# A change to a kernel

A Trainium2 kernel in Tile. Each change is traced through the code before it is run; then its result is given, and at the end why.

## The inputs

From the reference program:

~~~python
D_MODEL = 1024
BATCH = 1
SEQ = 512
DEPTH = 1
DEC_BATCH = 1
DEC_SEQ = 64
PAST_LEN = 1024
CHUNK = 64
EPS = 1e-6
D_FF = 4096
SSD_HEADS = 16
SSD_HEAD_DIM = 64
SSD_WIDTH = SSD_HEADS * SSD_HEAD_DIM
SSD_GROUPS = 4
SSD_STATE = 128
SSD_CONV = 4
SSD_CONV_DIM = SSD_WIDTH + 2 * SSD_GROUPS * SSD_STATE
ATT_HEADS = 8
ATT_HEAD_DIM = 64
ATT_WIDTH = ATT_HEADS * ATT_HEAD_DIM
ATT_LEFT_CHUNKS = 8
ATT_PAST = ATT_LEFT_CHUNKS * CHUNK
REL_CLIP = 128
MLSTM_HEADS = 4
MLSTM_HEAD_DIM = 128
MLSTM_WIDTH = MLSTM_HEADS * MLSTM_HEAD_DIM
IN_SIZES = (SSD_WIDTH, SSD_CONV_DIM, SSD_HEADS,
            ATT_WIDTH, ATT_WIDTH, ATT_WIDTH,
            MLSTM_WIDTH, MLSTM_WIDTH, MLSTM_WIDTH, MLSTM_WIDTH, MLSTM_HEADS, MLSTM_HEADS,
            3 * D_MODEL)
IN_DIM = sum(IN_SIZES)
kernel_name = "hybrid_streaming_ssd_band_mlstm_step"
~~~

The reference program's inputs, by name, type and shape:

~~~text
x_prompt: float32 [1, 512, 1024]
x_sample: float32 [1, 64, 1024]
cache_attn_k: float32 [1, 1, 512, 8, 64]
cache_attn_v: float32 [1, 1, 512, 8, 64]
state_ssd: float32 [1, 1, 16, 64, 128]
state_ssd_conv: float32 [1, 1, 3, 2048]
state_mlstm_c: float32 [1, 1, 4, 128, 128]
state_mlstm_n: float32 [1, 1, 4, 128]
state_mlstm_m: float32 [1, 1, 4]
norm_ffn1: float32 [1, 1024]
w_ffn1_in: float32 [1, 1024, 8192]
w_ffn1_out: float32 [1, 4096, 1024]
norm_mix: float32 [1, 1024]
w_in: float32 [1, 1024, 9752]
ssd_conv_w: float32 [1, 4, 2048]
ssd_conv_b: float32 [1, 2048]
ssd_dt_bias: float32 [1, 16]
ssd_a_log: float32 [1, 16]
ssd_d: float32 [1, 16]
ssd_norm: float32 [1, 1024]
attn_rel_bias: float32 [1, 257, 8]
mlstm_gate_bias: float32 [1, 8]
mlstm_norm: float32 [1, 512]
w_proj_ssd: float32 [1, 1024, 1024]
w_proj_attn: float32 [1, 512, 1024]
w_proj_mlstm: float32 [1, 512, 1024]
w_out: float32 [1, 1024, 1024]
norm_ffn2: float32 [1, 1024]
w_ffn2_in: float32 [1, 1024, 8192]
w_ffn2_out: float32 [1, 4096, 1024]
final_norm: float32 [1024]
~~~

## The kernel

This version passes the check below. Parts that the changes do not touch are left out, as marked.

~~~python
from collections import deque
from contextlib import ExitStack, contextmanager, nullcontext
from functools import partial
import numpy as np
import concourse.bass as bass
import concourse.tile as tile
from concourse import mybir
from concourse.masks import make_identity
F32 = mybir.dt.float32
F32R = mybir.dt.float32r
AF = mybir.ActivationFunctionType
ALU = mybir.AluOpType
AX = mybir.AxisListType
T = 576
TP = 512
HALVES = ((0, 256), (256, 320))
CH = [(0, 128), (128, 128), (256, 128), (384, 128), (512, 64)]
NB = 51
NS = 123
FH = 288
NPLAIN = 4
BUFS = {"g": 9, "t": 5, "P": 4, "Q": 2, "bias": 2}
FBUFS = {"P": 5, "g": 5, "s": 3}
WBUFS = {"wr": 5, "wx": 4, "wy": 2, "ph": 6, "pl": 6}
PBUFS = {"s": 2, "x": 2, "v": 1}
NWARM = 14
AHEAD = 5
EVAC = 300
NGATES = {10: 0, 11: 4}
STAY = (8, 9, 10, 11)
ORDER = [(c[0], int(c[1])) for c in "a0 a1 m0 s0 a2 a3 s1 m1 s2 m2 s3 m3".split()]
TC = {"schedule_with_timeline_sim": True}
C_G1, C_GM, C_GS, C_G2, C_GF = 0, 8, 16, 24, 32
C_D = 40
C_CW = 48
C_CB = 112
C_ML = 128
C_GB = 132
C_AL = 183
C_M0 = 134
C_CS = 135
C_N = 203
O_Z, O_X, O_B, O_C, O_DT = 0, 1024, 2048, 2560, 3072
O_AQ, O_AK, O_AV = 3088, 3600, 4112
O_MQ, O_MK, O_MV, O_MO, O_MI, O_MF = 4624, 5136, 5648, 6160, 6672, 6676
O_GS, O_GA, O_GM = 6680, 7704, 8728
class Rows(list):
    def __getitem__(self, at):
        p, k, t = at
        return super().__getitem__(k)[p, t]
class Hybrid:
    def __init__(self, ctx, tc, I, O):
        self.tc, self.nc, self.I, self.O = tc, tc.nc, I, O
        self.op = None
        self.stay = {}
        self.plan = []
        self.splan = []
        self.ahead = {}
        self.pin = {}
        self.b_i = 0
        self.jobs, self.gap, self.side = deque(), 0, iter(())
        nc = self.nc
        self.const = ctx.enter_context(tc.tile_pool(name="const", bufs=1))
        self.dram = ctx.enter_context(tc.tile_pool(name="scr", bufs=1, space=bass.MemoryType.DRAM))
        c = self.const
        self.R1 = c.tile([128, 8, T], F32, name="R1")
        self.rs = c.tile([128, T], F32, name="rs")
        self.small = ctx.enter_context(tc.tile_pool(name="small", bufs=8, reuse_waits="tile"))
        self.wt = ctx.enter_context(tc.tile_pool(name="wt", bufs=1, reuse_waits="tile"))
        self.xs = self.dram.tile([128, 8, T], F32, name="xs")
        self.ys = [self.dram.tile([128, T], F32, name=f"ys{i}") for i in range(16)]
        self.gs = [self.dram.tile([128, T], F32, name=f"gs{i}") for i in range(24)]
        self.scr = self.dram.tile([24, T], F32, name="scr_rows")
    @contextmanager
    def pools(self, name, **which):
        with ExitStack() as s:
            for n, kw in which.items():
                kw = kw or {}
                setattr(self, n, s.enter_context(self.tc.tile_pool(name=name + n, bufs=1, reuse_waits="tile", **kw)))
            yield
    PS = dict(space=bass.MemoryType.PSUM)
    def operand_tiles(self, pool):
        TG, ops = {}, {}
        for group in ((self.T_X1,), (self.T_X4,), (self.T_X3, self.T_A11), (self.T_A22,), (self.T_A21, self.T_X2)):
            n = len(group)
            hl = [pool.tile([128, n, 4, FH], F32R, name=f"T{p}{n}{group[0]}") for p in "HL"]
            TG[group[0]] = hl
            for i, t in enumerate(group):
                ops[t] = [v[:, i, :, :] for v in hl]
        return TG, ops
    def pair_of(self, pool, shape, names):
        return [pool.tile(shape, F32R, name=n) for n in names]
    @contextmanager
    def ffn_phase(self, name):
        with self.wide(name), self.pools(name, tp=None, wp=None):
            self.mixer = False
            self.TG, self.T = self.operand_tiles(self.tp)
            self.hidden = ExitStack()
            self.hidden_tiles(name)
            yield
            self.hidden.close()
    @contextmanager
    def wide(self, name):
        with self.pools(name, acc=self.PS, psp=self.PS):
            self.pbufs = {"x": 2}
            self.banks, self.bank_i = 6, 0
            yield
    def hidden_tiles(self, name):
        self.hidden.close()
        self.hidden.enter_context(self.pools(name, yp=dict(side="right"), qp=dict(side="right")))
        self.sqp = self.qp, {"na": 1, "sq": 2}
        self.YH, self.YL = self.pair_of(self.yp, [128, 8, T], ("YH", "YL"))
    def t(self, tag, shape=(128, T)):
        pool = self.gp if tag == "g" else self.fp
        return pool.tile(list(shape), F32, name=tag, tag=tag, bufs=BUFS[tag])
    def P(self, shape=(128, T)):
        pool, bufs = (self.fp, BUFS["P"]) if self.mixer else (self.wp, FBUFS["P"])
        return pool.tile(list(shape), F32, name="P", tag="P", bufs=bufs)
    def Q(self, shape=(128, 5, 128)):
        return self.fp.tile(list(shape), F32, name="Q", tag="Q", bufs=BUFS["Q"])
    def unit(self, shape, tag, bufs):
        return self.fp.tile(list(shape), F32, name=tag, tag=tag, bufs=bufs)
    def b(self, step, r0):
        i = 2 + self.b_i % 2 * 3
        self.b_i += 1
        self.nc.scalar.dma_start(self.R1[:, i:i + 2, :], self.rows(r0, 128, step))
        return [self.R1[:, i + j, :] for j in range(3)]
    def bank(self):
        i = self.bank_i % self.banks
        self.bank_i += 1
        return self.acc.tile([128, 512], F32, name="acc", tag=f"acc{i}", bufs=1)
    def half_bank(self, i):
        return self.acc.tile([128, 512], F32, name="acc", tag=f"acc{i}", bufs=1)[:, :FH]
    def ps(self, tag):
        return self.psp.tile([128, 512], F32, name="ps_" + tag, tag=tag, bufs=self.pbufs[tag])
    def squares(self, tag):
        pool, bufs = self.sqp
        if pool is self.op:
            return self.op.tile([128, T], F32, name=bufs[tag], tag=bufs[tag], bufs=2)[:, :320]
        if pool is self.wp:
            o = self.ring("wr") if tag == "na" else pool.tile([128, T], F32, name="g", tag="g", bufs=FBUFS["g"])
            return o[:, :320]
        return pool.tile([128, 320], F32, name=tag, tag=tag, bufs=bufs[tag])
    def sm(self):
        return self.small.tile([128, 8], F32, name="sm", tag="sm")
    def setup(self):
        nc, c = self.nc, self.const
        self.cst = c.tile([128, C_N], F32, name="cst")
        self.ones = c.tile([128, 128], F32, name="ones")
        nc.gpsimd.memset(self.ones, 1.0)
        self.mhalf = c.tile([128, 1], F32, name="mhalf")
# ... lines 152 to 156 left out
        self.ident = c.tile([128, 128], F32, name="ident")
        make_identity(nc, self.ident)
        self.mask = c.tile([128, 128], F32, name="mask")
        nc.gpsimd.affine_select(out=self.mask, in_=self.ones, compare_op=ALU.is_ge, fill=0.0,
                                base=0, pattern=[[1, 128]], channel_multiplier=-1)
        self.zero = c.tile([128, 3], F32, name="zero")
        nc.gpsimd.memset(self.zero, 0.0)
    def weights(self, desc):
        nc = self.nc
        if desc in self.ahead:
            return self.ahead.pop(desc)
        i = len(self.plan)
        self.plan.append(desc)
        out = []
        for c in range(0, 1024, 512):
            w = self.ring("wr")
            nc.sync.dma_start(w, self.I["wblk"][i][:, c:c + 512])
            out.append(self.parts(w))
        return out
    def ring(self, tag, dt=F32, shape=(128, 512)):
        pool = self.gp if tag == "wy" else self.wt
        return pool.tile(list(shape), dt, name=tag, tag=tag, bufs=WBUFS[tag])
    def parts(self, src):
        n = src.shape[1]
        return self.split(src, self.ring("ph", F32R)[:, :n], self.ring("pl", F32R)[:, :n])
    def col(self, name, n0):
        return (name, 0, 1024, n0, 128), [(0, 128, 8)]
    def matmuls(self, ps, h, parts, c0, step, nk, xh, xl, k0):
        nc = self.nc
        a, n = HALVES[h]
        for k in range(nk):
            o = k * step + c0
            hi, lo = parts[o // 512]
            wsl = slice(o % 512, o % 512 + 128)
            for i, (wt, xx) in enumerate(((hi, xh), (hi, xl), (lo, xh))):
                nc.tensor.matmul(ps[:, :n], wt[:, wsl], xx[:, k0 + k, a:a + n],
                                 start=(k == 0 and i == 0), stop=(k == nk - 1 and i == 2))
    def gemm(self, tiles, xh, xl, k0=0, half_major=False, order=(0, 1)):
# ... lines 195 to 207 left out
        for desc, outs in tiles:
            wt = self.weights(desc)
            for c0, evac in outs:
                for h in range(2):
# ... lines 212 to 214 left out
                    evac(h, ps[:, :n], slice(a, a + n))
    def split(self, src, hi, lo):
        self.nc.scalar.copy(hi, src)
        self.nc.vector.tensor_tensor(lo, src, hi.bitcast(F32), op=ALU.subtract)
        return hi, lo
    def sumsq(self, x, k, h, acc, first=None):
        nc = self.nc
        a, n = HALVES[h]
        if first is True or first is None and k == 0:
            nc.scalar.activation(acc[:, :n], x[:, k, a:a + n], AF.Square)
            return
        sq = self.squares("sq")
        nc.scalar.activation(sq[:, :n], x[:, k, a:a + n], AF.Square)
        nc.vector.tensor_tensor(acc[:, :n], acc[:, :n], sq[:, :n], op=ALU.add)
    def rsqrt(self, r, src, m, scale, eps=1e-6):
        nc = self.nc
        first = nc.vector.tensor_scalar(r[:, :m], src, scale, eps, op0=ALU.mult, op1=ALU.add)
        second = nc.gpsimd.tensor_tensor(r[:, :m], r[:, :m], self.mhalf.broadcast_to([128, m]), op=ALU.pow)
        return first.ins, second.ins
    def total(self, sqs, n, pt):
        for c in range((n + 127) // 128):
            L = min(128, n - c * 128)
            for i, sq in enumerate(sqs):
                last = self.nc.tensor.matmul(pt[:L, c:c + 1], sq[:, c * 128:c * 128 + L], self.ones[:, 0:1],
                                             start=(i == 0), stop=(i == len(sqs) - 1))
        return last.ins
    def spread(self, pt, n):
# ... lines 242 to 248 left out
        ps = self.ps("x")
        for c in range((n + 127) // 128):
            L = min(128, n - c * 128)
            nc.tensor.matmul(ps[:, c * 128:c * 128 + L], r[:L, c:c + 1].broadcast_to([L, 128]), self.ident[:L, :L],
                             start=True, stop=True)
        return ps, first
    def scaled(self, x, g0, hi, lo, k, sl, tile=False):
        nc = self.nc
        g = self.cst[:, g0 + k:g0 + k + 1]
        x = x if tile else x[:, k, sl]
        nc.scalar.activation(hi[:, k, sl], x, AF.Copy, scale=g)
        nc.vector.scalar_tensor_tensor(lo[:, k, sl], x, g, hi[:, k, sl].bitcast(F32),
                                       op0=ALU.mult, op1=ALU.subtract)
    def norm(self, x, g0, hi, lo):
        nc = self.nc
        with self.tc.high_priority(offset=1500):
            for h, (a, n) in enumerate(HALVES):
                sl = slice(a, a + n)
                acc = self.squares("na")
                for k in range(8):
                    self.scaled(x, g0, hi, lo, k, sl)
                    self.sumsq(x, k, h, acc)
                pt = self.ps("x")
                self.total([acc], n, pt)
                nc.scalar.copy(self.rs[:, sl], self.spread(pt, n)[0][:, :n])
    def norm_first(self, x, g0, hi, lo, pin):
        nc, tc = self.nc, self.tc
        after = []
        for h, (a, n) in enumerate(HALVES):
            sl = slice(a, a + n)
            sq = self.s0.tile([128, 8, n], F32, name="sq0", tag=f"sq{h}")
# ... lines 280 to 296 left out
        with self.tc.high_priority(offset=1500):
# ... lines 298 to 338 left out
    def operands(self, x, g0, kk):
        nc = self.nc
        put = lambda src, t: self.split(src, *(v[:, :, kk, :] for v in self.TG[t]))
        buf = lambda tag: self.op.tile([128, 2, FH], F32, name=tag, tag=tag, bufs=2)
# ... lines 343 to 348 left out
        d1 = buf("xd")
        nc.vector.tensor_tensor(d1, b1, b2[:, 1:2, :].broadcast_to([128, 2, FH]), op=ALU.subtract)
        put(d1, self.T_X3)
        d2 = buf("xd")
# ... lines 353 to 359 left out
    def fetch_sums(self, desc):
        nc = self.nc
        i = len(self.splan)
        self.splan.append(desc)
        w = desc[4] * 128
        src = self.I["sblk"][i].rearrange("p (q c) -> p q c", q=4)[:, :, :w]
        x12 = self.ring("wx", shape=(128, 2, 512))[:, :, :w]
        nc.sync.dma_start(x12, src[:, 0:2, :])
        return {"x12": x12, "src": src}, lambda: nc.gpsimd.dma_start(x12, src[:, 1:3, :], accum_op=ALU.add)
    def fetch(self, raw):
        for q in (2, 3, 0) if self.mixer else (0, 2, 3):
            raw[q] = self.ring("wr")[:, :raw["src"].shape[2]]
            self.nc.sync.dma_start(raw[q], raw["src"][:, q, :])
    def operand(self, raw, t):
        x12 = raw["x12"]
        add = lambda o, one, two: self.nc.gpsimd.tensor_tensor(o, one, two, op=ALU.add)
        if not self.mixer:
            if t in (self.T_X3, self.T_X4):
                add(x12[:, 0, :], x12[:, 0, :], raw[2 if t == self.T_X3 else 3])
            x3 = x4 = x12[:, 0, :]
        else:
            if t in (self.T_X3, self.T_X4) and "x3" not in raw:
                raw["x3"], raw["x4"] = self.ring("wy"), self.ring("wy")
                add(raw["x3"], x12[:, 0, :], raw[2])
                add(raw["x4"], raw["x3"], raw[3])
            x3, x4 = raw.get("x3"), raw.get("x4")
        return self.parts({self.T_X1: x12[:, 0, :], self.T_X2: x12[:, 1, :], self.T_X3: x3, self.T_X4: x4,
                           self.T_A11: raw[0], self.T_A22: raw[2], self.T_A21: raw[3]}[t])
    def stream(self, seq, order, banks):
        uses = [(n - d, t) for n in range(len(seq) + 1) for d, t in order if 0 <= n - d < len(seq)]
        raw, ops, st, begin = {}, {}, {}, {}
        def make(n, t):
            for m in range(n, min(n + 3, len(seq))):
                if m not in raw:
                    raw[m], begin[m] = self.fetch_sums(seq[m][0])
                if m in begin and (m < n + 2 or t == self.T_X3):
                    begin.pop(m)()
                if m < n + 2 and 0 not in raw[m]:
                    self.fetch(raw[m])
            ops[n, t] = self.operand(raw[n], t)
        for i, (n, t) in enumerate(uses):
            for u in uses[(i + AHEAD if i else 0):i + AHEAD + 1]:
                make(*u)
            _, moving, on = seq[n]
            o = st.setdefault(n, {})
            first = t in (self.T_X1, self.T_X4, self.T_A11)
            if first:
                o[t] = self.half_bank(banks(n)[t])
            ps = o[{self.T_X4: self.T_X4, self.T_A21: self.T_X4, self.T_A11: self.T_A11}.get(t, self.T_X1)]
            self.product(ps, ops.pop((n, t)), moving[t], first)
            with nullcontext() if self.mixer else self.tc.high_priority(offset=EVAC):
                on(t, ps)
            if t == self.T_X2:
                del raw[n], st[n]
    def pairs(self, seq):
        nc = self.nc
        order = ((0, self.T_X1), (0, self.T_A11), (1, self.T_A22), (0, self.T_X4), (0, self.T_X3), (1, self.T_X2),
                 (0, self.T_A21))
        H = (slice(0, FH), slice(FH, T))
        def tmp(ps, scale):
            o = self.gp.tile([128, FH], F32, name="uv", tag="uv", bufs=4)
            with self.tc.high_priority(offset=EVAC):
                nc.scalar.activation(o, ps, AF.Copy, scale=scale)
            return o
        def emit(ps, scale, other=None, op=None):
            def go(dst, a=0, b=FH, func=None):
                with self.tc.high_priority(offset=EVAC):
                    if other is None:
                        nc.scalar.activation(dst, ps[:, a:b], func or AF.Copy, scale=scale)
                        return
                    nc.vector.scalar_tensor_tensor(dst, ps[:, a:b], scale, other[:, a:b], op0=ALU.mult, op1=op)
                if func:
                    nc.scalar.activation(dst, dst, func)
            return go
        def pair(tiles, done):
            ((name, c1), s1, put1), ((_, c2), s2, put2) = tiles
            o = {}
            def on(t, ps):
                if t == self.T_X1:
                    o["v"] = tmp(ps, s1)
                elif t == self.T_X4:
                    o["m6"] = tmp(ps, s2)
                elif t == self.T_A11:
                    put1(1, H[1], emit(ps, s1, o["v"], ALU.add))
                elif t == self.T_X3:
                    o["u"] = tmp(ps, s2)
                elif t == self.T_A21:
                    put2(1, H[1], emit(ps, s2, o["u"], ALU.subtract))
                elif t == self.T_A22:
                    put2(0, H[0], emit(ps, -s2, o["m6"], ALU.add))
                else:
                    put1(0, H[0], emit(ps, s1))
                    if done:
                        done()
            return (name, 0, c1, c2, 4), self.T, on
        self.stream([pair(*p) for p in seq], order, lambda n: {self.T_X1: n % 2, self.T_X4: 2, self.T_A11: 2})
    def tick(self):
        next(self.side, None)
        if self.gap:
            self.gap -= 1
        while not self.gap and self.jobs:
            gap = next(self.jobs[0], None)
            if gap is None:
                self.jobs.popleft()
            else:
                self.gap = gap
    def drain(self):
        for _ in self.side:
            pass
        for job in self.jobs:
            for _ in job:
                pass
        self.jobs.clear()
    def plain(self, tiles, half_major=False):
        def evac(scale, put):
            def go(h, ps, sl):
                def emit(dst, a=0, b=None, func=None):
                    b = ps.shape[1] if b is None else b
                    self.nc.vector.scalar_tensor_tensor(dst, ps[:, a:b], scale, self.rs[:, sl.start + a:sl.start + b],
                                                        op0=ALU.mult, op1=ALU.mult)
                    if func:
                        self.nc.scalar.activation(dst, dst, func)
                put(h, sl, emit)
            return go
        self.gemm([((name, 0, 1024, c, 128), [(0, evac(scale, put))]) for (name, c), scale, put in tiles],
                  self.XH, self.XL, half_major=half_major)
    def product(self, ps, ops, moving, start):
        self.tick()
        hi, lo = ops
        th, tl = moving
        nk = hi.shape[1] // 128
        for kk in range(nk):
            wsl = slice(kk * 128, (kk + 1) * 128)
            for i, (wt, xx) in enumerate(((hi, th), (hi, tl), (lo, th))):
                self.nc.tensor.matmul(ps, wt[:, wsl], xx[:, kk, :], start=(start and kk == 0 and i == 0),
                                      stop=(kk == nk - 1 and i == 2), skip_group_check=True)
    def swiglu(self, done):
        nc = self.nc
        s = {}
        def on(t, ps):
            if t == self.T_X1:
                s["g"] = self.wp.tile([128, 2, FH], F32, name="g", tag="g", bufs=FBUFS["g"])
                nc.scalar.copy(s["g"][:, 1, :], ps)
            elif t == self.T_A11:
                nc.vector.tensor_tensor(s["g"][:, 1, :], ps, s["g"][:, 1, :], op=ALU.add)
            elif t in (self.T_X3, self.T_X4):
                s[t] = self.P((128, FH))
                nc.scalar.copy(s[t], ps)
            elif t == self.T_A22:
                a = s[self.T_X4]
                nc.vector.tensor_tensor(a, a, ps, op=ALU.subtract)
                nc.scalar.activation(a, a, AF.Silu)
            elif t == self.T_A21:
                a = s[self.T_X3]
                nc.vector.tensor_tensor(a, ps, a, op=ALU.subtract)
                nc.scalar.activation(a, a, AF.Silu)
                nc.gpsimd.tensor_tensor(s["g"][:, 1, :], s["g"][:, 1, :], a, op=ALU.mult)
            else:
                nc.vector.tensor_tensor(s["g"][:, 0, :], ps, s[self.T_X4], op=ALU.mult)
                done(s["g"])
        return on
    def residual(self, x, m, done):
        parts = {self.T_X1: (0, 1, 0.5), self.T_A11: (0, 1, 0.5), self.T_X3: (1, 1, -0.5), self.T_X4: (1, 0, 0.5),
                 self.T_A22: (1, 0, -0.5), self.T_A21: (1, 1, 0.5), self.T_X2: (0, 0, 0.5)}
        def on(t, ps):
            e, h, scale = parts[t]
            o = x[:, 2 * m + e, h * FH:(h + 1) * FH]
            self.nc.vector.scalar_tensor_tensor(o, ps, scale, o, op0=ALU.mult, op1=ALU.add)
            if t == self.T_X2 and done:
                done()
        return on
    def hidden_operands(self, kk, b1, b2):
        nc = self.nc
        put = lambda src, t: self.split(src, *(v[:, kk, :] for v in self.T2[t]))
        sub = lambda o, one, two: nc.vector.tensor_tensor(o, one, two, op=ALU.subtract)
        (b11, b12), (b21, b22) = ((b[:, 0, :], b[:, 1, :]) for b in (b1, b2))
        put(b22, self.T_X1)
        yield 1
        for t, b in ((self.T_A11, b12), (self.T_X3, b11)):
            d = self.P((128, FH))
            sub(d, b, b22)
            put(d, t)
            yield 1
        put(b11, self.T_X4)
        yield 1
        for t, one, two in ((self.T_A22, b22, b21), (self.T_A21, b12, b11), (self.T_X2, b21, b11)):
            sub(one, one, two)
            put(one, t)
            yield 1
    def rest(self, k, h):
        return [v[:, 3, :] for v in self.T2[(self.T_X1, self.T_A11, self.T_X4, self.T_A22)[2 * k + h]]]
    def hidden_parts(self, k, g):
        for h in range(2):
            self.split(g[:, h, :], *self.rest(k, h))
            yield 1
    def ffn(self, x, g0, win, wout, name, last=(0, 1)):
        nc = self.nc
        rs = self.rs
        def evac_a(box):
            def go(h, ps, sl):
                s = self.op.tile([128, 320], F32, name="s", tag="s", bufs=FBUFS["s"])
                n = ps.shape[1]
                nc.vector.tensor_tensor(s[:, :n], ps, rs[:, sl], op=ALU.mult)
                nc.scalar.activation(s[:, :n], s[:, :n], AF.Silu)
                nc.gpsimd.tensor_tensor(s[:, :n], s[:, :n], rs[:, sl], op=ALU.mult)
                box[h] = s
            return go
        def evac_b(box):
            def go(h, ps, sl):
                n = ps.shape[1]
                if h == 0:
                    box["g"] = self.wp.tile([128, 2, FH], F32, name="g", tag="g", bufs=FBUFS["g"])
                g = box["g"].rearrange("p h t -> p (h t)")
                nc.vector.tensor_tensor(g[:, sl], ps, box[h][:, :n], op=ALU.mult)
            return go
        def evac_o(ot):
            def go(h, ps, sl):
                nc.vector.scalar_tensor_tensor(x[:, ot, sl], ps, 0.5, x[:, ot, sl], op0=ALU.mult, op1=ALU.add)
            return go
        def at(c, j):
            return (8 * c + (j if c == 3 and j > 5 else j % 2 * (3 if c == 3 else 4) + j // 2)) * 128
        boxes = [{} for _ in range(NPLAIN)]
        tiles = []
        for j, box in enumerate(boxes):
            tiles.append(((win, 0, 1024, at(0, j), 128), [(0, evac_a(box))]))
            tiles.append(((win, 0, 1024, 4096 + at(0, j), 128), [(0, evac_b(box))]))
        with self.pools(name, op=None):
            self.gemm(tiles[:3], self.YH, self.YL, half_major=True)
# ... lines 588 to 591 left out
        def second_tiles():
            self.hidden.close()
            self.hidden.enter_context(self.pools(name, yp=dict(side="right")))
            _, self.T2 = self.operand_tiles(self.yp)
        second_tiles()
        got, free = {}, [True]
        def flush():
            if not free[0]:
                return
            for c, j in sorted(got):
                if c == 3 and j > 5:
                    self.jobs.append(self.hidden_parts(j - 6, got.pop((c, j))))
                elif j % 2 == 0 and (c, j + 1) in got:
                    self.jobs.append(self.hidden_operands(j // 2, got.pop((c, j)), got.pop((c, j + 1))))
                    if j == 6:
                        free[0] = False
        def unit(c, j):
            def done(g):
                got[c, j] = g
                flush()
            return (win, 0, 4096 + at(c, j), at(c, j), 4), self.T, self.swiglu(done)
        def out(c, m):
            def done():
                free[0] = True
                flush()
            return ((wout, 1024 * c, 256 * m, 256 * m + 128, 3 if c == 3 else 4), self.T2,
                    self.residual(x, m, done if m == 3 else None))
        for j, box in enumerate(boxes):
            got[0, j] = box["g"]
        flush()
        seq = [unit(0, j) for j in range(NPLAIN, 8)]
        for c in range(1, 4):
            seq += [unit(c, j) for j in range(2)] + [out(c - 1, m) for m in range(4)] + [unit(c, j) for j in range(2, 8)]
        seq += [out(3, m) for m in range(4)]
        order = ((0, self.T_X1), (1, self.T_A22), (0, self.T_A11), (1, self.T_A21), (0, self.T_X3), (1, self.T_X2),
                 (0, self.T_X4))
        self.stream(seq, order, lambda n: {self.T_X1: n % 3, self.T_A11: 3, self.T_X4: 4 + n % 2})
        self.drain()
        wt = {}
        for n, halves in [(n, (0, 1)) for n in range(6)] + [(n, (h,)) for h in last for n in (6, 7)]:
            m = n // 4
            if m not in wt:
                wt[m] = self.weights((wout, 3840, 256, m * 512, 512))
            for h in halves:
                ps = self.bank()[:, :FH]
                for k, (hi, lo) in enumerate(wt[m]):
                    th, tl = self.rest(k, h)
                    wsl = slice(n % 4 * 128, n % 4 * 128 + 128)
                    for i, (w, t) in enumerate(((hi, th), (hi, tl), (lo, th))):
                        nc.tensor.matmul(ps, w[:, wsl], t, start=(k == 0 and i == 0), stop=(k == 1 and i == 2))
                evac_o(n)(h, ps, slice(h * FH, (h + 1) * FH))
        self.sqp = self.wp, None
    def gates(self, pre):
        nc, TM = self.nc, self.TM
        view = lambda i, w: self.R1[:, i, 0:5 * w].rearrange("p (c w) -> p c w", w=w)
        X, u, d, p, q = view(1, 24), view(2, 20), view(3, 20), view(4, 20), view(5, 20)
        nc.gpsimd.memset(X[64:128, 4, :], 0.0)
        ps = self.ps("x")
        for c, (a, n) in enumerate(CH):
            nc.tensor.transpose(ps[:n, c * 24:(c + 1) * 24], pre[0:24, a:a + n], self.ident[0:24, 0:24])
        nc.vector.tensor_copy(X[:, 0:4, :], ps[:, 0:96].rearrange("p (c w) -> p c w", w=24))
        nc.vector.tensor_copy(X[:64, 4, :], ps[:64, 96:120])
        yield
        S = X[:, :, 0:20]
# ... lines 656 to 677 left out
        ps = self.ps("x")
# ... lines 679 to 685 left out
        ps, ps2 = self.ps("x"), self.ps("s")
# ... lines 687 to 689 left out
        for dst, r, m in ((b, 96, 4), (g, 64, 4), (RT, 32, 16)):
            nc.scalar.copy(dst[0:m, 0:512], ps[r:r + m, :])
            nc.scalar.copy(dst[0:m, 512:576], ps2[r:r + m, 0:64])
        nc.sync.dma_start(self.scr[0:16, :], RT[0:16, :])
        yield
        ms = self.small.tile([128, 8], F32, name="ms", tag="ms", bufs=1)
# ... lines 696 to 704 left out
        for c, (a, n) in enumerate(CH):
            nc.scalar.activation(ei[0:4, a:a + n], M[0:4, a:a + n], AF.Exp, scale=-1.0, bias=ms[0:4, c:c + 1])
        nc.sync.dma_start(self.scr[20:24, :], ei[0:4, :])
        nm = g
        nc.scalar.activation(nm[0:4, :], M[0:4, :], AF.Copy, scale=-1.0)
        nc.sync.dma_start(self.scr[16:20, :], nm[0:4, :])
        nc.vector.tensor_tensor(b[0:4, :], b[0:4, :], M[0:4, :], op=ALU.add)
        mo = self.small.tile([128, 2], F32, name="mo", tag="mo", bufs=1)
# ... lines 713 to 718 left out
        ps = self.ps("x")
# ... lines 720 to 723 left out
    def rows(self, r0, n, step=0):
        return bass.AP(self.scr.tensor, self.scr.offset + r0 * T, [[0, n]] + [[step * T, 2]] * bool(step) + [[1, T]])
    def attn_gemm(self, i):
        nc = self.nc
        out, count = {}, {}
        def put(then):
            def go(h, sl, emit):
                if then not in out:
                    out[then] = self.t("g")
                emit(out[then][:, sl])
                count[then] = count.get(then, 0) + 1
                if count[then] == 2 and then != "q":
                    nc.sync.dma_start(self.O[then][i * 128:(i + 1) * 128, :], out[then])
            return go
        tiles = [(("w_in", O_AQ + i * 128), 0.125, put("q")),
                 (("w_in", O_AK + i * 128), 1.0, put("k")), (("w_in", O_AV + i * 128), 1.0, put("v"))]
        return tiles, out
    def tok_major(self, src, dst, c0=0, s0=512):
        nc = self.nc
        ps = self.ps("x")
        for c in range(4):
            nc.tensor.transpose(ps[:, c * 128:(c + 1) * 128], src[:, c * 128:(c + 1) * 128], self.ident)
        with self.tc.high_priority(offset=EVAC):
            nc.scalar.copy(dst[:, 0:4, c0:c0 + 128], ps.rearrange("p (c f) -> p c f", f=128))
        ps2 = self.ps("x")
        nc.tensor.transpose(ps2[0:64, 0:128], src[:, s0:s0 + 64], self.ident)
        with self.tc.high_priority(offset=EVAC):
            nc.vector.tensor_copy(dst[0:64, 4, c0:c0 + 128], ps2[0:64, 0:128])
    def attn(self, i, t):
        nc = self.nc
        q, kT, vT = t["q"], t["k"], t["v"]
        H = (slice(0, 64), slice(64, 128))
# ... lines 756 to 772 left out
        def scaled(P, nk, total):
            r = self.sm()
            nc.vector.reciprocal(r[:, 0:1], total)
            nc.scalar.activation(P[:, :nk], P[:, :nk], AF.Copy, scale=r[:, 0:1])
        def turned(P, nk):
            PT = self.Q()
            for k0 in range(0, nk, 512):
                pt = self.ps("x")
                n = min(512, nk - k0)
                L = min(n, 128)
# ... lines 783 to 824 left out
        for c in range(4):
            PT = [turned(P, 128 * (c + 1)) for P in Ps]
# ... lines 827 to 835 left out
        PT = turned(Ps[0], 576)
# ... lines 837 to 848 left out
        def put(key, func=None):
            def go(hf, sl, emit):
                if key not in out:
                    out[key] = self.t("g")
                emit(out[key][:, sl], func=func)
            return go
        tiles = [(("w_in", off + h * 128), sc, put(d, f))
                 for off, d, sc, f in ((O_MK, "k", 128 ** -0.5, None), (O_MV, "v", 1.0, None), (O_MQ, "q", 1.0, None),
                                       (O_MO, "o", 0.5, AF.Tanh))]
        return tiles, out
    def ml(self, h, t):
# ... lines 860 to 872 left out
        D = self.P()
# ... lines 874 to 895 left out
        C = None
        for c, (a, n) in enumerate(CH):
            if c == 4:
                C = C0
# ... lines 900 to 914 left out
            C = C2
# ... lines 916 to 978 left out
        def zed(j, col):
            return ("w_in", col), 1.0, lambda h, sl, emit: emit(self.R1[:, j, sl])
        tiles = [conv("B", 8 + g, O_B + g * 128), conv("C", 12 + g, O_C + g * 128),
                 conv("x0", 2 * g, O_X + g * 256), conv("x1", 2 * g + 1, O_X + g * 256 + 128),
                 zed(0, O_Z + g * 256), zed(1, O_Z + g * 256 + 128)]
        return tiles, out
    def ssd(self, g, t):
# ... lines 986 to 992 left out
        last = nc.scalar.activation(self.R1[:, 0, :], self.R1[:, 0, :], AF.Silu)
# ... lines 994 to 1000 left out
        ps = self.ps("s")
# ... lines 1002 to 1006 left out
        ps = self.ps("s")
# ... lines 1008 to 1013 left out
        for j in range(2):
# ... lines 1015 to 1078 left out
            D = self.cst[:, C_D + 2 * g + j:C_D + 2 * g + j + 1]
# ... lines 1080 to 1096 left out
            R = self.R1[:, j, :]
# ... lines 1098 to 1106 left out
    def ssd_norm(self):
        self.nc.sync.dma_start(self.O["co"], self.co)
        yield 2
        for (a, n), acc in zip(HALVES, self.ss):
            pt = self.ps("x")
            self.total([acc], n, pt)
            yield 1
            self.nc.scalar.copy(self.rs[:, a:a + n], self.spread(pt, n)[0][:, :n])
            yield 1
    def merge_gates(self, i):
        nc = self.nc
        def put(n):
            box = []
            def go(h, sl, emit):
                if not box:
                    box.append(self.t("g"))
                emit(box[0][:, sl], func=AF.Tanh)
                box.append(h)
                if n in STAY:
                    self.stay[n] = box[0]
                elif len(box) == 3:
                    nc.sync.dma_start(self.gs[n], box[0])
            return go
        return [(("w_in", O_GS + n * 128), 0.5, put(n)) for n in (2 * i, 2 * i + 1)]
    def merge(self):
        nc, tc = self.nc, self.tc
        def rows():
            return [Rows(self.mp.tile([128, T], F32R, name=f"Y{v}", tag=f"{v}{i}", bufs=1) for i in range(8)) for v in "HL"]
        ys = [self.mp.tile([128, T], F32, name="y", tag="y", bufs=4) for _ in range(4)]
        YH, YL = rows()
        merged = self.mp.tile([128, 8, T], F32, name="merged")
        ZH, ZL = [Rows(self.xp.tile([128, T], F32R, name=f"Z{v}{i}") for i in range(8)) for v in "HL"]
        def load(src, eng=nc.gpsimd):
            y = ys.pop() if ys else self.mp.tile([128, T], F32, name="y", tag="y", bufs=4)
            eng.dma_start(y, src)
            return y
        gates = deque((8 * b + n) for b in (1, 2, 0) for n in range(8))
        loaded = deque()
        def fill(n):
            while gates and len(loaded) < n:
                i = gates.popleft()
                if i in STAY:
                    y = self.stay[i]
                else:
                    y = self.t("g")
                    self.last = nc.gpsimd.dma_start(y, self.gs[i]).ins
                loaded.append((i, y))
        def put(n, branch):
            box = {}
            def go(h, ps, sl):
                if not box:
                    i, box["t"] = loaded.popleft()
                    assert i == 8 * branch + n
                    fill(5)
                t = box["t"][:, sl]
                o = merged[:, n, sl] if branch == 1 else t
                nc.vector.scalar_tensor_tensor(o, t, 1.0, ps, op0=ALU.add, op1=ALU.mult)
                if branch != 1:
                    nc.gpsimd.tensor_tensor(merged[:, n, sl], merged[:, n, sl], t, op=ALU.add)
            return go
        def heads(*which, eng=nc.gpsimd):
            for i in which:
                y = load(self.ys[i], eng)
                if i < 4:
                    self.split(y, YH[:, i, :], YL[:, i, :])
                else:
                    self.scaled(y, C_ML - 4, YH, YL, i, slice(0, T), tile=True)
        def half(branch, which):
            w = ("w_proj_attn", "w_proj_mlstm")[branch - 1]
            for m in which:
                self.gemm([((w, 0, 512, m * 256, 256), [(e * 128, put(2 * m + e, branch)) for e in range(2)])],
                          YH, YL, k0=4 * branch - 4)
        def ssd(which):
            for k in which:
                y = load(self.ys[8 + k])
                nc.vector.scalar_tensor_tensor(y, y, self.cst[:, C_GS + k:C_GS + k + 1], self.rs,
                                               op0=ALU.mult, op1=ALU.mult)
                self.split(y, ZH[:, k, :], ZL[:, k, :])
        with tc.high_priority(offset=1500):
# ... lines 1186 to 1196 left out
        tiles = [(("w_proj_ssd", 0, 1024, n * 128, 128), [(0, put(n, 0))]) for n in range(8)]
# ... lines 1198 to 1203 left out
        XH, XL = rows()
# ... lines 1205 to 1208 left out
        def res(n):
            def go(h, ps, sl):
                nc.vector.scalar_tensor_tensor(self.R1[:, n, sl], ps, 0.5, self.R1[:, n, sl], op0=ALU.mult, op1=ALU.add)
            return go
        tiles = [(("w_out", 0, 1024, n * 128, 128), [(0, res(n))]) for n in range(8)]
# ... lines 1214 to 1216 left out
    def run(self):
# ... lines 1218 to 1240 left out
        with self.pools("m", gp=dict(side="right")):
            with self.pools("m", tp=None):
                self.TG, self.T = self.operand_tiles(self.tp)
                self.co = self.gp.tile([128, 16, 6], F32, name="co")
                self.TM = self.gp.tile([128, 5, 128], F32, name="TM")
# ... lines 1246 to 1249 left out
        with self.ffn_phase("c"):
            self.norm(x, C_G2, self.YH, self.YL)
            self.ffn(x, C_G2, "w_ffn2_in", "w_ffn2_out", "c", last=(1, 0))
            self.norm_out(x, C_GF, (self.O["y0"], self.O["y1"]))
        assert (len(self.plan), len(self.splan)) == (NB, NS), (len(self.plan), len(self.splan))
    def branches(self, x):
        nc = self.nc
# ... lines 1257 to 1269 left out
            def put_gate(h, sl, emit):
                emit(pre[:, sl])
                nc.vector.tensor_scalar(pre[:, sl], pre[:, sl], self.cst[:, C_GB:C_GB + 1], None, op0=ALU.add)
            self.plain([(("gate", 0), 1.0, put_gate)])
        with self.pools("m", acc=self.PS, psp=self.PS, fp=None):
            self.pbufs = PBUFS
            self.sqp = self.fp, {"sq": 2}
            na = self.fp.tile([128, T], F32, name="sumsq")
            self.ss = [na[:, a:a + n] for a, n in HALVES]
            def queue(n):
                self.jobs.append(units[ORDER[n][0]][1](ORDER[n][1], got[ORDER[n]][1]))
                if n == len(ORDER) - 1:
                    self.jobs.append(self.ssd_norm())
            queue(0)
            queue(1)
            self.side = self.gates(pre)
            seq = []
            gates = iter((0, 1, 2, 3, 8, 9, 10, 11, 6, 7, 4, 5))
            for n in range(2, len(ORDER)):
                for u in ORDER[n:n + 2]:
                    if u not in got:
                        got[u] = units[u[0]][0](u[1])
                tiles = got[ORDER[n]][0]
                if len(tiles) % 2:
                    tiles = tiles + [got[ORDER[n + 1]][0].pop()]
                seq += [(tiles[j:j + 2], None) for j in range(0, len(tiles), 2)]
                seq[-1] = (seq[-1][0], partial(queue, n))
                seq += [(self.merge_gates(next(gates)), None) for _ in range(NGATES.get(n, 1))]
            self.pairs(seq)
            self.drain()
_INS = {"xT": (1024, T), "wblk": (NB, 128, 1024), "sblk": (NS, 128, 2048), "cst": (128, C_N), "bias": (128, 8, 256), "ckT": (512, 512),
        "cv": (512, 512), "s0": (128, 1024), "mc0": (4, 128, 129)}
_OUTS = {"y0": (256, 1024), "y1": (1024, T - 256), "k": (512, T), "v": (512, T), "s": (2, 128, 1024), "co": (128, 16, 6),
         "c": (2, 4, 128, 129), "m": (4, 2)}
def build(tc, I, O):
    with ExitStack() as ctx:
        k = Hybrid(ctx, tc, I, O)
        k.run()
    return k.plan, k.splan
def pack(plans, inp):
    plan, splan = plans
    a = {k: np.asarray(v) for k, v in inp.items()}
    f32 = np.float32
    out = {}
    out["xT"] = np.ascontiguousarray(np.concatenate([a["x_prompt"][0], a["x_sample"][0]], axis=0).T)
    w = {n: a[n][0] for n in ("w_ffn1_in", "w_ffn1_out", "w_in", "w_proj_attn", "w_proj_mlstm", "w_proj_ssd", "w_out",
                              "w_ffn2_in", "w_ffn2_out")}
    gate = np.zeros((1024, 128), f32)
    gate[:, 0:16] = w["w_in"][:, O_DT:O_DT + 16]
    gate[:, 16:20] = w["w_in"][:, O_MF:O_MF + 4]
    gate[:, 20:24] = w["w_in"][:, O_MI:O_MI + 4]
    w["gate"] = gate
    wb = np.empty((NB, 128, 1024), f32)
    for i, (n, r0, nr, c0, ncol) in enumerate(plan):
        blk = w[n][r0:r0 + nr, c0:c0 + ncol]
        wb[i] = blk.reshape(nr // 128, 128, ncol).transpose(1, 0, 2).reshape(128, 1024)
    out["wblk"] = wb
    sb = np.zeros((NS, 128, 4, 4, 128), f32)
    for i, (n, r0, c1, c2, nk) in enumerate(splan):
        r1 = r0 + nk * 128
        for q, (c, r) in enumerate(((c1, r0), (c1, r1), (c2, r1), (c2, r0))):
            sb[i, :, q, :nk] = w[n][r:r + nk * 128, c:c + 128].reshape(nk, 128, 128).transpose(1, 0, 2)
    out["sblk"] = sb.reshape(NS, 128, 2048)
    cst = np.zeros((128, C_N), f32)
    for c, n in ((C_G1, "norm_ffn1"), (C_GM, "norm_mix"), (C_GS, "ssd_norm"), (C_G2, "norm_ffn2")):
        cst[:, c:c + 8] = a[n][0].reshape(8, 128).T
    cst[:, C_GF:C_GF + 8] = a["final_norm"].reshape(8, 128).T
    cst[:, C_D:C_D + 8] = np.repeat(a["ssd_d"][0], 64).reshape(8, 128).T
    cst[:, C_CW:C_CW + 64] = a["ssd_conv_w"][0].reshape(4, 16, 128).transpose(2, 1, 0).reshape(128, 64)
    cst[:, C_CB:C_CB + 16] = a["ssd_conv_b"][0].reshape(16, 128).T
    cst[:, C_ML:C_ML + 4] = a["mlstm_norm"][0].reshape(4, 128).T
    cst[0:16, C_GB] = a["ssd_dt_bias"][0]
    cst[16:20, C_GB] = a["mlstm_gate_bias"][0, 4:]
    cst[20:24, C_GB] = a["mlstm_gate_bias"][0, :4]
    cst[:, C_AL:C_AL + 16] = a["ssd_a_log"][0]
    cst[0:4, C_M0] = a["state_mlstm_m"][0, 0]
    cst[:, C_CS:C_CS + 48] = a["state_ssd_conv"][0, 0].reshape(3, 16, 128).transpose(2, 1, 0).reshape(128, 48)
    out["cst"] = cst
    idx = np.minimum(np.arange(128)[:, None] - np.arange(256)[None, :] + 256, 256)
    tab = a["attn_rel_bias"][0]
    out["bias"] = np.ascontiguousarray(tab[idx.clip(0)].transpose(0, 2, 1))
    out["ckT"] = np.ascontiguousarray(a["cache_attn_k"][0, 0].reshape(512, 512).T)
    out["cv"] = np.ascontiguousarray(a["cache_attn_v"][0, 0].reshape(512, 512))
    out["s0"] = np.ascontiguousarray(a["state_ssd"][0, 0].reshape(1024, 128).T)
    out["mc0"] = np.ascontiguousarray(np.concatenate([a["state_mlstm_c"][0, 0], a["state_mlstm_n"][0, 0][:, :, None]], axis=2))
    return out
def unpack(r):
    y1, k, v = (np.ascontiguousarray(r[n].T) for n in ("y1", "k", "v"))
    y = np.concatenate([r["y0"], y1], axis=0)
    res = [y[:TP].reshape(1, TP, 1024), y[TP:].reshape(1, 64, 1024)]
    for i, sl in enumerate((slice(0, TP), slice(TP, T))):
        n = sl.stop - sl.start
        res += [k[sl].reshape(1, 1, n, 8, 64), v[sl].reshape(1, 1, n, 8, 64),
                r["s"][i].T.reshape(1, 1, 16, 64, 128),
                r["co"][:, :, 3 * i:3 * i + 3].transpose(2, 1, 0).reshape(1, 1, 3, 2048),
                r["c"][i, :, :, :128].reshape(1, 1, 4, 128, 128), r["c"][i, :, :, 128].reshape(1, 1, 4, 128),
                r["m"][:, i].reshape(1, 1, 4)]
    return tuple(np.ascontiguousarray(x) for x in res)
def kernel(**inputs):
    import concourse.bacc as bacc
    from concourse.bass_utils import run_bass_kernel_spmd
    nc = bacc.Bacc("TRN2", target_bir_lowering=False, num_devices=1, dynamic_dma_scratch_size=8192)
    I = {k: nc.dram_tensor("in_" + k, s, F32, kind="ExternalInput").ap() for k, s in _INS.items()}
    O = {k: nc.dram_tensor("out_" + k, s, F32, kind="ExternalOutput").ap() for k, s in _OUTS.items()}
    with tile.TileContext(nc, **TC) as tc:
        plan = build(tc, I, O)
    arrays = {"in_" + k: v for k, v in pack(plan, inputs).items()}
    r = run_bass_kernel_spmd(nc, [arrays], core_ids=[0]).results[0]
    return unpack({k: r["out_" + k] for k in _OUTS})
~~~

## The check

Each version is built for the chip and then run in the instruction-level simulator with its race detector on. The run must end, and the outputs must be finite and agree with the reference within bounds. A version can fail by a data race, a semaphore race, a deadlock, NaN or inf, wrong values, a read of memory that it has not written, or a refusal by the build. The simulator fills memory that was never written with NaN and refuses most reads of bytes that still belong to an earlier tile. Tile gives a tile its slot at its first write; tiles of one tag take their slots in the order in which the code first writes them, while other ready work may be reordered; a deadlock over slots is found when the kernel is built. The race detector takes semaphore waits and drains, with what follows from them, as order. Queue order serves between TensorE's matmuls and transposes, except in the row-tile case below; on another engine it does not order a compute instruction's write after an earlier compute instruction's read, whatever the distance. It also counts as data races, when nothing orders them, two engines on one PSUM bank and 32-partition quadrant, reads included; two matmuls from different row tiles of one tiling mode into one bank and quadrant; and two Pool instructions in which different Q7 cores both read or both write the same 16 partitions, the cores being counted from each operand's start partition. A wait on an engine's compute instruction covers its earlier compute instructions. Most reads of SBUF or PSUM bytes last written under another tensor's name are refused, padding included.

## Change 1, to the kernel above

~~~diff
--- before.py
+++ after.py
@@ -58,6 +58,7 @@
         self.ahead = {}
         self.pin = {}
         self.b_i = 0
+        self.then = None
         self.jobs, self.gap, self.side = deque(), 0, iter(())
         nc = self.nc
         self.const = ctx.enter_context(tc.tile_pool(name="const", bufs=1))
@@ -411,6 +412,8 @@
                 on(t, ps)
             if t == self.T_X2:
                 del raw[n], st[n]
+            if self.then:
+                self.then = self.then()
     def pairs(self, seq):
         nc = self.nc
         order = ((0, self.T_X1), (0, self.T_A11), (1, self.T_A22), (0, self.T_X4), (0, self.T_X3), (1, self.T_X2),
@@ -602,6 +605,8 @@
                 if c == 3 and j > 5:
                     self.jobs.append(self.hidden_parts(j - 6, got.pop((c, j))))
                 elif j % 2 == 0 and (c, j + 1) in got:
+                    if c == 3:
+                        self.jobs.append(iter((2,)))
                     self.jobs.append(self.hidden_operands(j // 2, got.pop((c, j)), got.pop((c, j + 1))))
                     if j == 6:
                         free[0] = False
@@ -610,36 +615,42 @@
                 got[c, j] = g
                 flush()
             return (win, 0, 4096 + at(c, j), at(c, j), 4), self.T, self.swiglu(done)
-        def out(c, m):
+        def rest(m, n):
+            w = self.ring("wr")
+            if m % 2 == 0:
+                self.tail = len(self.plan)
+                self.plan.append((wout, 3840, 256, m * 256, 512))
+            nc.sync.dma_start(w, self.I["wblk"][self.tail][:, m % 2 * 512:m % 2 * 512 + 512])
+            hi, lo = self.parts(w)
+            banks = deque((n % 3, (n + 2) % 3, 3, 4 + n % 2))
+            for e, h in ((0, 0), (0, 1), (1, 0), (1, 1)) if m < 3 else [(e, h) for h in last for e in range(2)]:
+                ps = self.half_bank(banks.pop())
+                for k in range(2):
+                    th, tl = self.rest(k, h)
+                    wsl = slice(k * 256 + e * 128, k * 256 + e * 128 + 128)
+                    for i, (w, t) in enumerate(((hi, th), (hi, tl), (lo, th))):
+                        nc.tensor.matmul(ps, w[:, wsl], t, start=(k == 0 and i == 0), stop=(k == 1 and i == 2))
+                evac_o(2 * m + e)(h, ps, slice(h * FH, (h + 1) * FH))
+        def out(c, m, n=None):
             def done():
+                if c == 3:
+                    self.then = partial(rest, m, n)
+                    return
                 free[0] = True
                 flush()
             return ((wout, 1024 * c, 256 * m, 256 * m + 128, 3 if c == 3 else 4), self.T2,
-                    self.residual(x, m, done if m == 3 else None))
+                    self.residual(x, m, done if m == 3 or c == 3 else None))
         for j, box in enumerate(boxes):
             got[0, j] = box["g"]
         flush()
         seq = [unit(0, j) for j in range(NPLAIN, 8)]
         for c in range(1, 4):
             seq += [unit(c, j) for j in range(2)] + [out(c - 1, m) for m in range(4)] + [unit(c, j) for j in range(2, 8)]
-        seq += [out(3, m) for m in range(4)]
+        seq += [out(3, m, len(seq) + m) for m in range(4)]
         order = ((0, self.T_X1), (1, self.T_A22), (0, self.T_A11), (1, self.T_A21), (0, self.T_X3), (1, self.T_X2),
                  (0, self.T_X4))
         self.stream(seq, order, lambda n: {self.T_X1: n % 3, self.T_A11: 3, self.T_X4: 4 + n % 2})
         self.drain()
-        wt = {}
-        for n, halves in [(n, (0, 1)) for n in range(6)] + [(n, (h,)) for h in last for n in (6, 7)]:
-            m = n // 4
-            if m not in wt:
-                wt[m] = self.weights((wout, 3840, 256, m * 512, 512))
-            for h in halves:
-                ps = self.bank()[:, :FH]
-                for k, (hi, lo) in enumerate(wt[m]):
-                    th, tl = self.rest(k, h)
-                    wsl = slice(n % 4 * 128, n % 4 * 128 + 128)
-                    for i, (w, t) in enumerate(((hi, th), (hi, tl), (lo, th))):
-                        nc.tensor.matmul(ps, w[:, wsl], t, start=(k == 0 and i == 0), stop=(k == 1 and i == 2))
-                evac_o(n)(h, ps, slice(h * FH, (h + 1) * FH))
         self.sqp = self.wp, None
     def gates(self, pre):
         nc, TM = self.nc, self.TM
@@ -1322,6 +1333,9 @@
     wb = np.empty((NB, 128, 1024), f32)
     for i, (n, r0, nr, c0, ncol) in enumerate(plan):
         blk = w[n][r0:r0 + nr, c0:c0 + ncol]
+        if nr == 256:
+            wb[i] = blk.reshape(2, 128, 2, 256).transpose(1, 2, 0, 3).reshape(128, 1024)
+            continue
         wb[i] = blk.reshape(nr // 128, 128, ncol).transpose(1, 0, 2).reshape(128, 1024)
     out["wblk"] = wb
     sb = np.zeros((NS, 128, 4, 4, 128), f32)
~~~

### Trace

1. The hunks in order.
 - `self.then = None` in `__init__`: host state only.
 - `stream`: after each product and its `on`, `if self.then: self.then = self.then()`.
 - `flush`: `self.jobs.append(iter((2,)))` before each `hidden_operands` job with c == 3.
 - `rest(m, n)`: one `wr` tile, one `ph` and one `pl` tile, four half banks, plan entries of shape 256 x 512. `out` gains `n`, and its `done` sets `self.then` when c == 3.
 - `seq`: the last four entries get n = len(seq) + m.
 - The final loop over `wt` is removed, with its `self.weights` and `self.bank()` calls.
 - `pack`: a new layout when `nr == 256`.

2. When does `rest` run? `done` is called from `residual` at `t == self.T_X2`, after its `scalar_tensor_tensor`. The hook follows in the same trip, and `rest` returns None, so it runs once per m. With L = len(seq), out(3, m) has n = L-4+m. A full period p of `uses` is X1(p), A22(p-1), A11(p), A21(p-1), X3(p), X2(p-1), X4(p), indices 0 to 6. So `rest(0, L-4)` runs in period L-3, index 5.

3. Do its banks hit a live accumulation? `banks.pop()` gives 4 + n%2, then 3, (n+2)%3, n%3.
 - Bank 4 + n%2 held X4(n); its last write and read belong to A21(n), index 3.
 - Bank 3 held A11(n+1), read at index 2.
 - (n+2)%3 was X1's bank for n-1, finished one period earlier.
 - n%3 has just been read at X2(n).
 - The live bank is (n+1)%3, which is not in the list, and X4(n+1) next opens 4 + (n+1)%2.
 Each tag has one buffer, and all users of its previous tile are already emitted, so no bank conflict arises. Each group of six matmuls starts with `start=(k == 0 and i == 0)`. The bank-wide clearing that the Trainium skill's PSUM page describes touches no open group.

4. Packing. `blk.reshape(2, 128, 2, 256).transpose(1, 2, 0, 3)` gives p, half, k, column. The DMA takes 512 columns at `m % 2 * 512`, which is k = 0 then k = 1, 256 columns each. `wsl` starts at k*256 + e*128, so it selects output 2m+e. `self.tail` is set at m = 0 and m = 2, and the plan still grows by two. Only this weight has `nr == 256` among the printed descriptors. The inner `w` of the matmul loop rebinds after `hi, lo` are made, so it does no harm. The operands keep the removed loop's kinds: F32R weights and moving data from SBUF, a PSUM output.

5. Are the moving operands written before `rest(0)`? `self.rest(k, h)` reads row 3 of T2 tiles, written by `hidden_parts` for units (3, 6) and (3, 7). Unit (3, 7) is entry L-5, and its `done` comes in period L-4, index 5. The pair j = 4, 5 is queued two periods earlier: a gap of 2 and seven steps, about 9 of those 14 ticks. Then come two steps for each `hidden_parts`. The last ends early in period L-3, before index 5. The added gap closes here.

6. Can the new weight tile get a slot? `w = self.ring("wr")` draws on `WBUFS["wr"]` = 5, while the stream also fetches ahead through that ring. At the X2(L-4) trip, `make` has covered five further uses: X4(L-3), X1(L-2), A22(L-3), A11(L-2), A21(L-3).
 - make(L-2, X1) loops m over L-2 and L-1, and both satisfy `m < n + 2`. So raw[L-2] and raw[L-1] have each had `fetch` emitted: `wr` tiles 0, 2, 3.
 - raw[L-3]: tile 0 went to A11, tile 2 to A22, tile 3 to A21. All three final readers are emitted.
 - raw[L-2]: tile 0 went to A11(L-2), emitted. Tile 2 awaits A22(L-2), tile 3 awaits A21(L-2).
 - raw[L-1]: tiles 0, 2, 3 have no reader yet.
 Five tiles still hold slots: two of L-2 and three of L-1. The new `w` is sixth in first-write order.

7. Is that harmless, since the stream overcommits this ring already? At make(L-2, X1) raw[L-3] has tiles 2, 3 pending, raw[L-2] three, and raw[L-1] adds three: eight over five slots. There the late fetch DMA waits for splits such as A22(L-3), emitted later in code. Those splits write `ph` and `pl` tiles, none of which ahead of them needs the waiting fetch. They can therefore be scheduled first, and the fetch proceeds.

8. The same test for `w`. A slot comes free only after one of:
 - A22(L-2) or A21(L-2), splits of raw[L-2][2] and [3];
 - A11(L-1), A22(L-1) or A21(L-1), splits of raw[L-1].
 All five are made in trips after `rest(0)`. Each is `self.parts(...)`, so its first instruction is a write of a new `ph` tile. But `hi, lo = self.parts(w)` in `rest(0)` has already taken the earlier place in `ph` and `pl`. Tiles of one tag are first written in code order, so the five splits cannot write theirs before `rest(0)` writes its own.

9. The cycle: `scalar.copy(hi, src)` of `rest(0)` waits for the DMA into `w`. That DMA waits for a `wr` slot. The slot waits for a split such as A22(L-2). The split's `ph` tile waits behind the first write of the `rest(0)` tile. Could a free `ph` slot break it? `ph` has 6 slots: five live operands plus this one, so space exists, but order is what holds the later splits back. The gpsimd adds of X3 and X4 need no `ph` tile, yet they are not the last readers of tiles 2 and 3.

10. Later calls: for `rest(1)`, n = L-3, no further raw is fetched; only raw[L-1][2] and [3] plus `w` are outstanding, three of five. So only m = 0 is affected. The removed loop called `weights` after the whole stream, when every raw tile had its reader emitted.

11. Weighing: banks, packing, plan counts and T2 contents close. The `wr` ring at m = 0 does not: five pending raw tiles fill five slots, and every release lies behind the new tile's own `ph` write. This follows from counts, not timing, so the expected outcome is a slot deadlock found while the kernel is built.

Verdict before the run: it deadlocks (chance of passing: 7 in 100).

### Result

The version deadlocked.

~~~text
DeadlockException: Deadlock detected!
Tile wx_8039 (needed by I-8040, InstDMACopy from kernel.py::368) is waiting for a slot of tag 'wx' (without tag= or offset=, a tile's tag is its name) of pool 'wt' (bufs=4); all of that tag's slots are held by wx_6449, wx_6590, wx_6746, wx_8030.
Tile wr_6929 (needed by I-6930, InstDMACopy from kernel.py::623) is waiting for a slot of tag 'wr' (without tag= or offset=, a tile's tag is its name) of pool 'wt' (bufs=5); all of that tag's slots are held by wr_6742, wr_6744, wr_6866, wr_6868, wr_6870.
If the tiles on a line above must be live at the same time, raise bufs= for their tag or give some of them another tag.
  line 1388, in kernel: with tile.TileContext(nc, **TC) as tc:
~~~

## Trying a fix

Steps 6, 8 and 9 found this: `wr_6929`, written at line 623, is the sixth tile; 6742, 6744 match the two of L-2, and 6866, 6868, 6870 the three of L-1. The `wx_8039` wait likely follows from the stuck stream. The weight needs a slot that earlier splits release.

~~~diff
--- before.py
+++ after.py
@@ -617,5 +617,5 @@
             return (win, 0, 4096 + at(c, j), at(c, j), 4), self.T, self.swiglu(done)
         def rest(m, n):
-            w = self.ring("wr")
+            w = self.ring("wx", shape=(128, 2, 512))[:, 0, :]
             if m % 2 == 0:
                 self.tail = len(self.plan)
~~~

At `rest(0)` the `wx` tiles of L-3, L-2 and L-1 are pending, three of four slots; the last reader of L-4 is its X2 split, already emitted. Later calls find fewer pending. The tile keeps the ring's shape, so space is unchanged, and `ph` has one free slot after the X2(L-4) product. The remaining risk is a second fault in the left-out phase code or in the interleaved matmuls, which the deadlock hid. Chance of passing: 84 in 100.

The patched version passed the check.

The pass confirms that `rest` builds and gives right outputs with its weight in `wx`, and with it the bank list and the packing; it does not isolate the added gap, and the patched version was not run on a chip. The patch cures the fault and keeps the change whole. It leaves half of each borrowed tile unused, and the next phase's first `wx` fetches come behind these tiles in slot order.

## Why change 1 failed

The deciding rule is Tile's slot order, given with the check: tiles of one tag are first written in code order. A load may therefore wait only for a slot whose last reader can run before the load's own consumer. In the passing kernel `self.weights` ran after `stream` and `drain`, when every `wr` reader stood earlier in code. In `wx`, the slot of L-4 meets the same condition.

On a chip. The build stops while the instructions are being ordered, so no program exists and nothing reaches a chip.

The trace in hindsight. Steps 6 to 9 decided it, and they hold. Their five pending tiles agree with the five holders printed for `WBUFS["wr"]` = 5. Step 7's eight tiles and step 10's three of five for `rest(1)` also recount.

The trace did not foresee the wx line, which likely follows from the same stall, and the patched version passed without a change to any later fetch. It keeps the bank list, the packing and the gap job, so the pass bears out steps 3 and 4 in the simulator; whether the gap was needed was not tested. No step needed left-out lines.

To carry over. When a load that draws on a shared ring moves from after a prefetching stream into it, count the ring's tiles whose last reader comes later in code. If they fill the ring, check whether those readers must first write a tag in which the new load's consumer already has the earlier place.
